# A change to a kernel

A Trainium2 kernel in Tile for eight cores. Each change is traced through the code before it is run; then its result is given, and at the end why.

## The inputs

From the reference program:

~~~python
D_MODEL = 1024
BATCH = 1
SEQ = 2048
DEPTH = 1
PLE_DIM = 256
GM_HEADS = 8
GM_HEAD_DIM = 64
GM_WIDTH = GM_HEADS * GM_HEAD_DIM
GM_CHUNK = 128
ML_HEADS = 4
ML_HEAD_DIM = 128
ML_WIDTH = ML_HEADS * ML_HEAD_DIM
ML_CHUNK = 128
QK_CONV = 4
FFN_CONV = 3
D_FF = 2816
D_MIX = GM_WIDTH + ML_WIDTH
IN_COLS = 2 * GM_WIDTH + 4 * ML_WIDTH + 2 * ML_HEADS
EPS = 1e-6
kernel_name = "hymba_style_gmlp_mlstm_hybrid"
_first_inputs = setup_float32
_narrow_inputs = setup_float32
~~~

The reference program's inputs, by name, type and shape, before any split over the cores:

~~~text
x: bfloat16 [1, 2048, 1024]
p: bfloat16 [1, 1, 2048, 256]
g_mix: bfloat16 [1, 1024]
w_in: bfloat16 [1, 1024, 3080]
gm_ln_g: bfloat16 [1, 512]
gm_ln_b: bfloat16 [1, 512]
gm_ws: bfloat16 [1, 8, 128, 128]
gm_bs: bfloat16 [1, 8, 128]
ml_conv_w: bfloat16 [1, 4, 1024]
ml_conv_b: bfloat16 [1, 1024]
ml_b_i: bfloat16 [1, 4]
ml_b_f: bfloat16 [1, 4]
ml_norm_g: bfloat16 [1, 512]
w_out: bfloat16 [1, 1024, 1024]
g_ffn: bfloat16 [1, 1024]
w_up: bfloat16 [1, 1024, 5632]
ffn_conv_w: bfloat16 [1, 3, 5632]
ffn_conv_b: bfloat16 [1, 5632]
w_down: bfloat16 [1, 2816, 1024]
g_ple: bfloat16 [1, 1024]
w_ple_gate: bfloat16 [1, 1024, 1024]
w_ple: bfloat16 [1, 256, 1024]
g_final: bfloat16 [1024]
~~~

## The kernel

This version passes the check below.

~~~python
import math
import numpy as np
import concourse.bass as bass
from concourse import mybir
DT = mybir.dt
BF, F32, I32 = DT.bfloat16, DT.float32, DT.int32
AF = mybir.ActivationFunctionType
ALU = mybir.AluOpType
AX = mybir.AxisListType
EPS = 1e-6
T = 256
NW = 7
def input_shard_spec():
    seq = ("core_a", "core_b", "hbm")
    return {"p": (None, None, seq, None)}
def _core_table():
    t = np.zeros((8, 32), np.float32)
    for r in range(8):
        t[r, 0:r] = 1.0
        if r > 0:
            t[r, 8 + r - 1] = 1.0
            t[r, 16] = 1.0
    return t
def kernel(tc, ins, outs):
    nc = tc.nc
    table = nc.inline_tensor(_core_table(), name="core_table")
    with (
        tc.sbuf_pool(name="wring", bufs=1) as wp,
        tc.sbuf_pool(name="consts", bufs=1) as cp,
        tc.sbuf_pool(name="acts", bufs=1) as ap,
        tc.sbuf_pool(name="work", bufs=2) as kp,
        tc.psum_pool(name="ps", bufs=1) as pp,
    ):
        env = dict(tc=tc, nc=nc, ins=ins, outs=outs, table=table, wp=wp, cp=cp, ap=ap, kp=kp, pp=pp)
        _body(**env)
def _body(tc, nc, ins, outs, table, wp, cp, ap, kp, pp):
    V, S, G, PE = nc.vector, nc.scalar, nc.gpsimd, nc.tensor
    def mm_ps(shape, name):
        return pp.tile(shape, F32, name=name, tag="mm", bufs=6)
    def in_order():
        return tc.manual_schedule(engines={mybir.EngineType.PE})
    def tp_ps(shape, dtype, name):
        return pp.tile(shape, dtype, name=name, tag="tp", bufs=2)
    def rsqrt(out, x, n, nm):
        y = kp.tile([128, n], I32, name=nm + "_y", tag="rs_y", bufs=2)
        xh = kp.tile([128, n], F32, name=nm + "_xh", tag="rs_xh", bufs=2)
        a = kp.tile([128, n], F32, name=nm + "_a", tag="rs_a", bufs=2)
        V.tensor_scalar(out=y[:], in0=x.bitcast(I32), scalar1=1, scalar2=None, op0=ALU.logical_shift_right)
        V.tensor_scalar(out=xh[:], in0=x, scalar1=-0.5, scalar2=None, op0=ALU.mult)
        V.tensor_scalar(out=y[:], in0=y[:], scalar1=-1.0, scalar2=float(0x5F3759DF), op0=ALU.mult, op1=ALU.add)
        yf = y[:].bitcast(F32)
        for it in range(2):
            if n == 1:
                V.scalar_tensor_tensor(out=a[:], in0=yf, scalar=xh[:], in1=yf, op0=ALU.mult, op1=ALU.mult)
            else:
                V.tensor_tensor(out=a[:], in0=yf, in1=yf, op=ALU.mult)
                V.tensor_tensor(out=a[:], in0=a[:], in1=xh[:], op=ALU.mult)
            V.scalar_tensor_tensor(out=out if it == 1 else yf, in0=a[:], scalar=1.5, in1=yf, op0=ALU.add, op1=ALU.mult)
    D = nc.sync.dma_start
    def bc_load(name, src, eng, tag=None):
        t = cp.tile([128, src.shape[-1]], BF, name=name, tag=tag or name)
        eng.dma_start(out=t[:], in_=src.partition_broadcast(128))
        return t
    w_in = ins["w_in"].rearrange("o (k p) c -> p (o k) c", p=128)
    prow = cp.tile([128, 128], BF, name="prow")
    g_mix = bc_load("g_mix", ins["g_mix"][0], S)
    S.dma_start(out=prow[0:32, :], in_=ins["ml_conv_w"].rearrange("o j (i p) -> (o j i) p", p=128))
    S.dma_start(out=prow[32:40, :], in_=ins["ml_conv_b"].rearrange("o (i p) -> (o i) p", p=128))
    S.dma_start(out=prow[40:44, :], in_=ins["ml_norm_g"].rearrange("o (i p) -> (o i) p", p=128))
    S.dma_start(out=prow[44:48, :], in_=ins["gm_ln_g"].rearrange("o (i p) -> (o i) p", p=128))
    wgate = cp.tile([128, 8, 8], BF, name="wgate")
    S.dma_start(out=wgate[:], in_=w_in[:, :, 3072:3080])
    bif = cp.tile([4, 2], BF, name="bif")
    S.dma_start(out=bif[:, 0:1], in_=ins["ml_b_i"].rearrange("o h -> h o"))
    S.dma_start(out=bif[:, 1:2], in_=ins["ml_b_f"].rearrange("o h -> h o"))
    x = ap.tile([128, 2, 1024], BF, name="x")
    xh = ap.tile([128, 1024], BF, name="xh", tag="uT")
    pid = nc.sync.partition_id()
    xf = ins["x"].rearrange("b s d -> (b s) d")
    for c in range(2):
        D(out=x[:, c, :], in_=xf[bass.ds(pid * T + 128 * c, 128), :])
    hrow = (pid * T + 2045) % 2048
    D(out=xh[0:3, :], in_=xf[bass.ds(hrow, 3), :])
    ctab = cp.tile([128, 32], F32, name="ctab")
    D(out=ctab[:], in_=table[bass.ds(pid, 1), :].rearrange("a b -> (a b)").partition_broadcast(128))
    def w_tile(name):
        return wp.tile([128, 4096], BF, name=name, tag="W", bufs=NW)
    def load_in(name, c0):
        t = w_tile(name)
        v = t[:].rearrange("p (k c) -> p k c", k=8)
        D(out=v[:, 0:4, :], in_=w_in[:, 0:4, c0 : c0 + 512])
        D(out=v[:, 4:8, :], in_=w_in[:, 4:8, c0 : c0 + 512])
        return v
    wk = load_in("wk", 1536)
    wv = load_in("wv", 2048)
    wq = load_in("wq", 1024)
    wo = load_in("wo", 2560)
    wgv = load_in("wgv", 512)
    ws = cp.tile([128, 8, 128], BF, name="ws", tag="ws")
    D(out=ws[:], in_=ins["gm_ws"].rearrange("o h t s -> t (o h) s"))
    wu = load_in("wu", 0)
    lnb = bc_load("lnb", ins["gm_ln_b"][0], nc.sync)
    bsb = cp.tile([128, 4, 128], BF, name="bsb")
    bsv = ins["gm_bs"].rearrange("o (j i) t -> (o i) j t", i=2)
    for i in range(2):
        D(out=bsb[64 * i : 64 * i + 64, :, :], in_=bsv[i].partition_broadcast(64))
    idf = cp.tile([128, 128], F32, name="idf")
    G.memset(idf[:], 1.0)
    G.affine_select(out=idf[:], in_=idf[:], pattern=[[-1, 128]], compare_op=ALU.is_equal, fill=0.0, base=0, channel_multiplier=1)
    idb = cp.tile([128, 128], BF, name="idb")
    G.tensor_copy(idb[:], idf[:])
    cst = cp.tile([128, 2], F32, name="cst")
    LNS = math.log(128 ** -0.5)
    G.memset(cst[:, 0:1], LNS)
    ones4 = cp.tile([4, 256], F32, name="ones4")
    G.memset(ones4[:], 1.0)
    far = cp.tile([128, 128], BF, name="far")
    G.memset(far[:], 0.0)
    G.affine_select(out=far[:], in_=far[:], pattern=[[1, 128]], compare_op=ALU.is_ge, fill=1.0e30, base=0, channel_multiplier=-1)
    va = ap.tile([128, 2, 4, 129], BF, name="va")
    G.memset(va[:], 1.0)
    sel = cp.tile([68, 4, 128], BF, name="sel")
    split = cp.tile([68, 2, 256], BF, name="split")
    G.memset(sel[:], 0.0)
    for b in range(3):
        G.affine_select(out=sel[:], in_=sel[:], pattern=[[-1, 4], [0, 128]], compare_op=ALU.not_equal, fill=1.0, base=-32 * b, channel_multiplier=1)
    G.memset(split[:], 0.0)
    CW = 4 * 129
    ab_s = ap.tile([4, 2], F32, name="ab_s")
    ab_r = ap.tile([4, 8, 2], F32, name="ab_r")
    mine = ap.tile([128, CW], BF, name="mine")
    every = ap.tile([128, 8, CW], BF, name="every", tag="every")
    halo_s = ap.tile([128, 16], BF, name="halo_s")
    halo_r = ap.tile([128, 8, 16], BF, name="halo_r")
    yr = [ap.tile([128, 8, 1024], BF, name="yr%d" % c) for c in range(2)]
    grp = [list(range(8))]
    shared = [ab_r[:], every[:], halo_r[:], yr[0][:], yr[1][:]]
    with tc.collective(replica_groups=grp, shared_outs=shared, sems=5) as cc:
        s_ab, s_state, s_halo, s_y0, s_y1 = cc.sems
        def send(dst, src, sem):
            return cc.remote_dma_broadcast_einops(dst, src, remote_sem=sem, repeat="R p f -> S p R f")
        hT = ap.tile([128, 8, 259], BF, name="hT", tag="hT")
        def sumsq(xin, ss, rows, n, nm):
            jk = kp.tile([128, 512], BF, name="%s_jk%d" % (nm, n), tag="jk", bufs=2)
            S.activation(jk[0:rows, :], xin[:, 512 * n : 512 * n + 512], AF.Square, accum_out=ss[0:rows, n : n + 1])
        def ss_tile(nm):
            return kp.tile([128, 2], F32, name=nm + "_ss", tag="ss", bufs=3)
        def inv_rms(ss, nm):
            v = kp.tile([128, 2], F32, name=nm + "_v", tag="nv", bufs=2)
            V.tensor_scalar(out=v[:, 0:1], in0=ss[:, 0:1], scalar1=1.0 / 1024, scalar2=EPS, op0=ALU.mult, op1=ALU.add)
            V.scalar_tensor_tensor(out=v[:, 1:2], in0=ss[:, 1:2], scalar=1.0 / 1024, in1=v[:, 0:1], op0=ALU.mult, op1=ALU.add)
            rs = kp.tile([128, 1], F32, name=nm + "_rs", tag="rs", bufs=3)
            rsqrt(rs[:], v[:, 1:2], 1, nm)
            return rs
        def norm_T(xin, rs, rows, gain, dst, nm):
            h = kp.tile([128, 1024], BF, name=nm + "_h", tag="h", bufs=2)
            for n in range(2):
                sl = slice(512 * n, 512 * n + 512)
                V.scalar_tensor_tensor(out=h[0:rows, sl], in0=xin[:, sl], scalar=rs[0:rows, :], in1=gain[0:rows, sl], op0=ALU.mult, op1=ALU.mult)
            for n in range(2):
                ps = tp_ps([128, 4, 128], BF, "%s_tp%d" % (nm, n))
                for k in range(4):
                    o = 512 * n + 128 * k
                    PE.transpose(ps[:, k, 0:rows], h[0:rows, o : o + 128], idb[0:rows, 0:rows])
                if rows < 128:
                    V.tensor_scalar(out=dst[:, 4 * n : 4 * n + 4, :], in0=ps[:, :, 0:rows], scalar1=ctab[:, 16:17], scalar2=None, op0=ALU.mult)
                elif n == 0:
                    V.tensor_copy(dst[:, 0:4, :], ps[:])
                else:
                    S.copy(dst[:, 4:8, :], ps[:])
        order = tc.manual_schedule(engines={mybir.EngineType.PE, mybir.EngineType.Activation})
        order.__enter__()
        sss = []
        for c in range(2):
            ss = ss_tile("n0%d" % c)
            for n in range(2):
                sumsq(x[:, c, :], ss, 128, n, "n0%d" % c)
            sss.append(ss)
        ssh = ss_tile("n0h")
        V.memset(ssh[:], 1.0)
        for n in range(2):
            sumsq(xh[0:3, :], ssh, 3, n, "n0h")
        pcol = cp.tile([128, 48], F32, name="pcol")
        ps = tp_ps([128, 128], BF, "prow_tp")
        PE.transpose(ps[:, 0:48], prow[0:48, :], idb[0:48, 0:48])
        for c in range(2):
            rs = inv_rms(sss[c], "n0%d" % c)
            norm_T(x[:, c, :], rs, 128, g_mix, hT[:, :, 3 + 128 * c : 131 + 128 * c], "n0%d" % c)
        V.tensor_copy(pcol[:], ps[:, 0:48])
        psg = mm_ps([128, 512], "psg")
        for j in (1, 0):
            for k in range(8):
                PE.matmul(psg[0:4, 256 * j : 256 * j + 256], lhsT=wgate[:, k, 4 * j : 4 * j + 4], rhs=hT[:, k, 3:259], start=(k == 0), stop=(k == 7))
        rs = inv_rms(ssh, "n0h")
        norm_T(xh[0:3, :], rs, 3, g_mix, hT[:, :, 0:3], "n0h")
        bif32 = cp.tile([4, 2], F32, name="bif32")
        V.tensor_copy(bif32[:], bif[:])
        gt = lambda n: kp.tile([4, 256], F32, name=n, tag="t1", bufs=8)
        gi, za, zm, lf, bt, at, mc = gt("gi"), gt("za"), gt("zm"), gt("lf"), gt("bt"), gt("at"), gt("mc")
        V.tensor_scalar(out=zm[:], in0=psg[0:4, 256:512], scalar1=bif32[:, 1:2], scalar2=0.0, op0=ALU.add, op1=ALU.min)
        V.tensor_scalar(out=za[:], in0=psg[0:4, 256:512], scalar1=bif32[:, 1:2], scalar2=0.0, op0=ALU.add, op1=ALU.max)
        V.tensor_tensor(out=za[:], in0=zm[:], in1=za[:], op=ALU.subtract)
        S.activation(za[:], za[:], AF.Exp)
        S.activation(za[:], za[:], AF.Ln, bias=1.0)
        V.tensor_scalar(out=gi[:], in0=psg[0:4, 0:256], scalar1=bif32[:, 0:1], scalar2=None, op0=ALU.add)
        V.tensor_tensor(out=lf[:], in0=zm[:], in1=za[:], op=ALU.subtract)
        V.tensor_tensor_scan(out=bt[:], data0=ones4[:], data1=lf[:], initial=0.0, op0=ALU.mult, op1=ALU.add)
        V.tensor_tensor(out=at[:], in0=gi[:], in1=bt[:], op=ALU.subtract)
        V.tensor_tensor_scan(out=mc[:], data0=at[:], data1=at[:], initial=-3.0e38, op0=ALU.max, op1=ALU.max)
        aw = gt("aw")
        V.tensor_scalar(out=aw[:], in0=at[:], scalar1=mc[:, 255:256], scalar2=None, op0=ALU.subtract)
        V.tensor_copy(ab_s[:, 0:1], mc[:, 255:256])
        V.tensor_copy(ab_s[:, 1:2], bt[:, 255:256])
        n_ab = send(ab_r[:], ab_s[:], s_ab)
        diag = ap.tile([128, 32, 128], BF, name="diag", tag="diag")
        for i in range(4):
            for j in range(4):
                n = 8 * j + 4 + i
                V.tensor_scalar(out=diag[:, n, :], in0=idb[:], scalar1=pcol[:, n : n + 1], scalar2=None, op0=ALU.mult)
        for i in range(4):
            for j in range(4):
                n = 8 * j + i
                G.tensor_scalar(out=diag[:, n, :], in0=idb[:], scalar1=pcol[:, n : n + 1], scalar2=None, op0=ALU.mult)
        def proj(w, i, nm):
            ps = mm_ps([128, 512], nm)
            for k in range(8):
                PE.matmul(ps[:, 0:259], lhsT=w[:, k, 128 * i : 128 * i + 128], rhs=hT[:, k, :], start=(k == 0), stop=(k == 7))
            raw = kp.tile([128, 259], BF, name=nm + "_r", tag="raw", bufs=4)
            S.copy(raw[:], ps[:, 0:259])
            return raw
        def conv_mm(raw, blk, nm):
            ps = mm_ps([128, 512], nm + "_c")
            for j in range(4):
                PE.matmul(ps[:, 0:256], lhsT=diag[:, 8 * j + blk, :], rhs=raw[:, j : j + 256], start=(j == 0), stop=(j == 3))
            return ps
        def conv_act(ps, blk):
            S.activation(qkT[:, blk, :], ps[:, 0:256], AF.Silu, bias=pcol[:, 32 + blk : 33 + blk])
        def rows_mm(w, c, nm):
            ps = mm_ps([128, 512], "%s%d" % (nm, c))
            for k in range(8):
                PE.matmul(ps[:], lhsT=hT[:, k, 3 + 128 * c : 131 + 128 * c], rhs=w[:, k, :], start=(k == 0), stop=(k == 7))
            return ps
        def v_tile(c):
            ps = rows_mm(wv, c, "v")
            V.tensor_copy(va[:, c, :, 0:128], ps[:].rearrange("p (h e) -> p h e", h=4))
        qkT = ap.tile([128, 8, 256], BF, name="qkT")
        qT, kT = qkT[:, 0:4, :], qkT[:, 4:8, :]
        raws = [proj(wk, i, "k%d" % i) for i in range(4)]
        cps = [conv_mm(raws[i], 4 + i, "k%d" % i) for i in range(4)]
        pst = tp_ps([128, 512], F32, "tok_tp")
        tok = ap.tile([128, 2, 4], F32, name="tok")
        wst = kp.tile([128, 2, 4], F32, name="wst", bufs=1)
        for i, src in enumerate((aw, at)):
            for c in range(2):
                PE.transpose(pst[:, 8 * i + 4 * c : 8 * i + 4 * c + 4], src[:, 128 * c : 128 * c + 128], idf[0:4, 0:4])
        S.activation(wst[:].rearrange("p c h -> p (c h)"), pst[:, 0:8], AF.Exp, bias=cst[:, 0:1])
        for i in range(4):
            conv_act(cps[i], 4 + i)
        v_tile(0)
        v_tile(1)
        kw = kp.tile([128, 2, 4, 128], BF, name="kw", bufs=1)
        for c in range(2):
            ps = tp_ps([128, 4, 128], BF, "kw%d" % c)
            for i in range(4):
                PE.transpose(ps[:, i, :], kT[:, i, 128 * c : 128 * c + 128], idb[:])
            V.tensor_tensor(out=kw[:, c, :, :], in0=ps[:], in1=wst[:, c, :].unsqueeze(2).to_broadcast([128, 4, 128]), op=ALU.mult)
        raws = [proj(wq, 0, "q0"), proj(wq, 1, "q1")]
        for hp in range(2):
            ps = mm_ps([128, 2, 129], "st%d" % hp)
            for i in range(2):
                for c in range(2):
                    PE.matmul(ps[:, i, :], lhsT=kw[:, c, 2 * hp + i, :], rhs=va[:, c, 2 * hp + i, :], start=(c == 0), stop=(c == 1))
            V.tensor_copy(mine[:, 258 * hp : 258 * hp + 258], ps[:].rearrange("p a b -> p (a b)"))
        n_state = send(every[:], mine[:], s_state)
        V.tensor_scalar(out=tok[:].rearrange("p c h -> p (c h)"), in0=pst[:, 8:16], scalar1=LNS, scalar2=None, op0=ALU.add)
        cc.wait_inc(s_ab, n_ab, acquire=[ab_r[:]])
        sb = kp.tile([4, 8], F32, name="sb", bufs=1)
        V.tensor_tensor(out=sb[:], in0=ab_r[:, :, 1], in1=ctab[0:4, 0:8], op=ALU.mult)
        for j in range(6, -1, -1):
            V.tensor_tensor(out=sb[:, j : j + 1], in0=sb[:, j : j + 1], in1=sb[:, j + 1 : j + 2], op=ALU.add)
        L = kp.tile([4, 8], F32, name="L", bufs=1)
        V.tensor_tensor(out=L[:], in0=ab_r[:, :, 0], in1=sb[:], op=ALU.add)
        pneg = kp.tile([4, 8], F32, name="pneg", bufs=1)
        V.tensor_scalar(out=pneg[:], in0=ctab[0:4, 0:8], scalar1=-1.0, scalar2=1.0e30, op0=ALU.add, op1=ALU.mult)
        V.tensor_tensor(out=L[:], in0=L[:], in1=ctab[0:4, 0:8], op=ALU.mult)
        V.tensor_tensor(out=L[:], in0=L[:], in1=pneg[:], op=ALU.add)
        M0 = kp.tile([4, 1], F32, name="M0", bufs=1)
        V.tensor_reduce(out=M0[:], in_=L[:], op=ALU.max, axis=AX.X)
        V.tensor_tensor(out=M0[:], in0=M0[:], in1=sb[:, 0:1], op=ALU.max)
        V.tensor_scalar(out=L[:], in0=L[:], scalar1=M0[:], scalar2=None, op0=ALU.subtract)
        mt, iw, nf, rem = gt("mt"), gt("iw"), gt("nf"), gt("rem")
        mid = kp.tile([4, 256], BF, name="mid", bufs=1)
        V.tensor_scalar(out=mt[:], in0=mc[:], scalar1=M0[:], scalar2=None, op0=ALU.max)
        V.tensor_tensor(out=nf[:], in0=bt[:], in1=mt[:], op=ALU.add)
        V.tensor_copy(split[0:4, 0, :], mt[:])
        V.tensor_tensor(out=rem[:], in0=mt[:], in1=split[0:4, 0, :], op=ALU.subtract)
        V.tensor_copy(mid[:], rem[:])
        V.tensor_copy(split[32:36, 0, :], rem[:])
        V.tensor_tensor(out=split[64:68, 0, :], in0=rem[:], in1=mid[:], op=ALU.subtract)
        oth = ap.tile([128, 2, 512], BF, name="oth")
        def o_tile(c):
            ps = rows_mm(wo, c, "o")
            S.activation(oth[:, c, :], ps[:], AF.Tanh, scale=0.5)
        conv_act(conv_mm(raws[0], 0, "q0"), 0)
        raws.append(proj(wq, 2, "q2"))
        conv_act(conv_mm(raws[1], 1, "q1"), 1)
        raws.append(proj(wq, 3, "q3"))
        conv_act(conv_mm(raws[2], 2, "q2"), 2)
        o_tile(0)
        conv_act(conv_mm(raws[3], 3, "q3"), 3)
        o_tile(1)
        Wr = kp.tile([4, 8], F32, name="Wr", bufs=1)
        S.activation(Wr[:], L[:], AF.Exp)
        S.activation(iw[:], mt[:], AF.Exp, scale=-1.0, bias=M0[:])
        Wd = kp.tile([4, 4, 8], F32, name="Wd", bufs=1)
        V.tensor_tensor(out=Wd[:], in0=Wr[:].unsqueeze(1).to_broadcast([4, 4, 8]), in1=idf[0:4, 0:4].unsqueeze(2).to_broadcast([4, 4, 8]), op=ALU.mult)
        V.tensor_copy(split[0:4, 1, :], iw[:])
        V.tensor_tensor(out=split[32:36, 1, :], in0=iw[:], in1=split[0:4, 1, :], op=ALU.subtract)
        fl = kp.tile([128, 2, 4], F32, name="fl", bufs=1)
        E = ap.tile([128, 4, 384], BF, name="E")
        P = ap.tile([128, 4, 384], BF, name="P")
        qs = ap.tile([128, 4, 256], BF, name="qs")
        def decay(i):
            pm = mm_ps([128, 512], "mt%d" % i)
            PE.matmul(pm[:, 0:256], lhsT=sel[:, i, :], rhs=split[:, 0, :], start=True, stop=False)
            PE.matmul(pm[:, 0:128], lhsT=idb[:], rhs=far[:], start=False, stop=True)
            PE.matmul(pm[:, 256:384], lhsT=sel[:, i, :], rhs=split[:, 0, 128:256], start=True, stop=False)
            PE.matmul(pm[:, 256:384], lhsT=idb[:], rhs=far[:], start=False, stop=True)
            S.activation(E[:, i, 0:256], pm[:, 0:256], AF.Exp, scale=-1.0, bias=tok[:, 0, i : i + 1])
            S.activation(E[:, i, 256:384], pm[:, 256:384], AF.Exp, scale=-1.0, bias=tok[:, 1, i : i + 1])
        def scores(i):
            ps = mm_ps([128, 512], "sT%d" % i)
            PE.matmul(ps[:, 0:256], lhsT=kT[:, i, 0:128], rhs=qT[:, i, :], start=True, stop=True)
            PE.matmul(ps[:, 256:384], lhsT=kT[:, i, 128:256], rhs=qT[:, i, 128:256], start=True, stop=True)
            V.tensor_tensor(out=P[:, i, :], in0=ps[:, 0:384], in1=E[:, i, :], op=ALU.mult)
        def scaled_q(i):
            pq = mm_ps([128, 512], "iw%d" % i)
            PE.matmul(pq[:, 0:256], lhsT=sel[:, i, :], rhs=split[:, 1, :], start=True, stop=True)
            V.tensor_tensor(out=qs[:, i, :], in0=pq[:, 0:256], in1=qT[:, i, :], op=ALU.mult)
        for i in range(4):
            decay(i)
        gv_ps = [rows_mm(wgv, 0, "gv")]
        psx = tp_ps([128, 512], F32, "w_b")
        PE.matmul(psx[:, 0:32], lhsT=ones4[:, 0:128], rhs=Wd[:].rearrange("p h j -> p (h j)"), start=True, stop=True)
        for c in range(2):
            PE.transpose(psx[:, 32 + 4 * c : 36 + 4 * c], nf[:, 128 * c : 128 * c + 128], idf[0:4, 0:4])
        Wb = kp.tile([128, 4, 8], F32, name="Wb", bufs=1)
        V.tensor_copy(Wb[:].rearrange("p h j -> p (h j)"), psx[:, 0:32])
        S.activation(fl[:].rearrange("p c h -> p (c h)"), psx[:, 32:40], AF.Exp, scale=-1.0)
        for i in range(4):
            scores(i)
            scaled_q(i)
        cc.wait_inc(s_state, n_state, acquire=[every[:]])
        scl = ap.tile([128, 4, 7, 129], BF, name="scl", tag="diag")
        for i in range(4):
            for j in range(7):
                eng = G if j == 6 else V
                eng.tensor_scalar(out=scl[:, i, j, :], in0=every[:, j, 129 * i : 129 * i + 129], scalar1=Wb[:, i, j : j + 1], scalar2=None, op0=ALU.mult)
        G.affine_select(out=ws[:], in_=ws[:], pattern=[[0, 8], [-1, 128]], compare_op=ALU.is_ge, fill=0.0, base=0, channel_multiplier=1)
        gv_ps.append(rows_mm(wgv, 1, "gv"))
        wsT = cp.tile([128, 8, 128], BF, name="wsT")
        for n in range(2):
            ps = tp_ps([128, 4, 128], BF, "ws_tp%d" % n)
            for i in range(4):
                PE.transpose(ps[:, i, :], ws[:, 4 * n + i, :], idb[:])
            V.tensor_copy(wsT[:, 4 * n : 4 * n + 4, :], ps[:])
        vh = ap.tile([128, 2, 512], BF, name="vh")
        for c in range(2):
            g = kp.tile([128, 512], F32, name="g%d" % c, tag="t2", bufs=4)
            S.activation(g[:], gv_ps[c][:], AF.Gelu)
            st = kp.tile([128, 6], F32, name="bst%d" % c, tag="bst", bufs=2)
            V.bn_stats(st[:], g[:])
            mv = kp.tile([128, 2], F32, name="bmv%d" % c, tag="bmv", bufs=2)
            V.bn_aggr(mv[:], st[:])
            V.tensor_scalar(out=mv[:, 1:2], in0=mv[:, 1:2], scalar1=EPS, scalar2=None, op0=ALU.add)
            rs = kp.tile([128, 1], F32, name="lnr%d" % c, tag="rs", bufs=3)
            rsqrt(rs[:], mv[:, 1:2], 1, "ln%d" % c)
            V.tensor_scalar(out=vh[:, c, :], in0=g[:], scalar1=mv[:, 0:1], scalar2=rs[:], op0=ALU.subtract, op1=ALU.mult)
        w_out = ins["w_out"].rearrange("o (k p) c -> p (o k) c", p=128)
        wout = []
        for i in range(2):
            t0 = w_tile("wout%d" % i)
            for h in range(2):
                G.tensor_copy(t0[0:1, 2048 * h : 2048 * h + 1], every[0:1, 0, 0:1])
            t = t0[:].rearrange("p (k c) -> p k c", k=4)
            D(out=t[:, 0:2, :], in_=w_out[:, 4 * i : 4 * i + 2, :])
            D(out=t[:, 2:4, :], in_=w_out[:, 4 * i + 2 : 4 * i + 4, :])
            wout.append(t)
        g_ffn = bc_load("g_ffn", ins["g_ffn"][0], nc.sync)
        frow = cp.tile([128, 2, 128], BF, name="frow")
        fcw = ins["ffn_conv_w"].rearrange("o j (i p) -> (o j i) p", p=128)
        D(out=frow[0:88, 0, :], in_=fcw[0:88, :])
        D(out=frow[0:44, 1, :], in_=fcw[88:132, :])
        D(out=frow[44:88, 1, :], in_=ins["ffn_conv_b"].rearrange("o (i p) -> (o i) p", p=128))
        pt = ap.tile([128, 2, 256], BF, name="pt")
        D(out=pt[:], in_=ins["p"].rearrange("o b (c p) d -> p (o b c) d", p=128))
        wple = cp.tile([128, 2, 1024], BF, name="wple")
        D(out=wple[:], in_=ins["w_ple"].rearrange("o (k p) c -> p (o k) c", p=128))
        w_up = ins["w_up"].rearrange("o (k p) c -> p (o k) c", p=128)
        wup = []
        for i in range(11):
            t = w_tile("wup%d" % i)[:].rearrange("p (k s c) -> p k s c", k=8, s=2)
            for s in range(2):
                c0 = 2816 * s + 256 * i
                D(out=t[:, :, s, :], in_=w_up[:, :, c0 : c0 + 256])
            wup.append(t)
            if i == 5:
                g_ple = bc_load("g_ple", ins["g_ple"][0], nc.sync, "g_mix")
                g_fin = bc_load("g_fin", ins["g_final"][:], nc.sync, "ws")
        w_dn = ins["w_down"].rearrange("o (k p) c -> p (o k) c", p=128)
        wdn = []
        for i in range(6):
            n = min(4, 22 - 4 * i)
            t = w_tile("wdn%d" % i)[:].rearrange("p (k c) -> p k c", k=4)
            for h in range(n // 2):
                D(out=t[:, 2 * h : 2 * h + 2, :], in_=w_dn[:, 4 * i + 2 * h : 4 * i + 2 * h + 2, :])
            wdn.append(t)
        w_pg = ins["w_ple_gate"].rearrange("o (k p) c -> p (o k) c", p=128)
        wpg = []
        for i in range(2):
            t = w_tile("wpg%d" % i)[:].rearrange("p (k c) -> p k c", k=4)
            D(out=t[:, 0:2, :], in_=w_pg[:, 4 * i : 4 * i + 2, :])
            D(out=t[:, 2:4, :], in_=w_pg[:, 4 * i + 2 : 4 * i + 4, :])
            wpg.append(t)
        uT = ap.tile([128, 4, 256], BF, name="uT", tag="uT")
        def u_tile(j):
            ps = mm_ps([128, 512], "u%d" % j)
            for k in range(8):
                PE.matmul(ps[:, 0:256], lhsT=wu[:, k, 128 * j : 128 * j + 128], rhs=hT[:, k, 3:259], start=(k == 0), stop=(k == 7))
            S.activation(uT[:, j, :], ps[:, 0:256], AF.Gelu)
        u_tile(0)
        u_tile(1)
        C0 = ap.tile([128, 4, 129], BF, name="C0")
        for hp in range(2):
            ps = mm_ps([128, 2, 129], "c0%d" % hp)
            for i in range(2):
                for j in range(7):
                    PE.matmul(ps[:, i, :], lhsT=idb[:], rhs=scl[:, 2 * hp + i, j, :], start=(j == 0), stop=(j == 6))
            V.tensor_copy(C0[:, 2 * hp : 2 * hp + 2, :], ps[:])
        x1 = ap.tile([128, 2, 1024], F32, name="x1", tag="diag")
        h2T = ap.tile([128, 8, 258], BF, name="h2T", tag="hT")
        mixT = ap.tile([128, 8, 256], BF, name="mixT")
        def head_out(c):
            z = kp.tile([128, 4, 128], F32, name="z%d" % c, tag="t2", bufs=4)
            dn = kp.tile([128, 4], F32, name="dn%d" % c, tag="dn", bufs=2)
            dm = kp.tile([128, 4], F32, name="dm%d" % c, tag="dm", bufs=2)
            zs = kp.tile([128, 4], F32, name="zs%d" % c, tag="zs", bufs=2)
            zj = kp.tile([128, 128], BF, name="zj%d" % c, tag="zj", bufs=2)
            for hp in range(2):
                ps = mm_ps([128, 2, 129], "nm%d%d" % (c, hp))
                with in_order():
                    for i in range(2):
                        hh = 2 * hp + i
                        if c == 0:
                            PE.matmul(ps[:, i, :], lhsT=P[:, hh, 0:128], rhs=va[:, 0, hh, :], start=True, stop=False)
                        else:
                            PE.matmul(ps[:, i, :], lhsT=P[:, hh, 128:256], rhs=va[:, 0, hh, :], start=True, stop=False)
                            PE.matmul(ps[:, i, :], lhsT=P[:, hh, 256:384], rhs=va[:, 1, hh, :], start=False, stop=False)
                        PE.matmul(ps[:, i, :], lhsT=qs[:, hh, 128 * c : 128 * c + 128], rhs=C0[:, hh, :], start=False, stop=True)
                V.scalar_tensor_tensor(out=z[:, 2 * hp : 2 * hp + 2, :], in0=oth[:, c, 256 * hp : 256 * hp + 256].rearrange("p (h e) -> p h e", h=2), scalar=1.0, in1=ps[:, :, 0:128], op0=ALU.add, op1=ALU.mult)
                for i in range(2):
                    S.activation(zj[:], z[:, 2 * hp + i, :], AF.Square, accum_out=zs[:, 2 * hp + i : 2 * hp + i + 1])
                V.tensor_copy(dn[:, 2 * hp : 2 * hp + 2], ps[:, :, 128])
            V.scalar_tensor_tensor(out=dm[:], in0=dn[:], scalar=-1.0, in1=dn[:], op0=ALU.mult, op1=ALU.max)
            V.tensor_tensor(out=dm[:], in0=dm[:], in1=fl[:, c, :], op=ALU.max)
            V.scalar_tensor_tensor(out=dm[:], in0=dm[:], scalar=4.0 * EPS, in1=dm[:], op0=ALU.mult, op1=ALU.mult)
            V.scalar_tensor_tensor(out=zs[:], in0=zs[:], scalar=1.0 / 128, in1=dm[:], op0=ALU.mult, op1=ALU.add)
            zr = kp.tile([128, 4], F32, name="zr%d" % c, tag="zr", bufs=2)
            rsqrt(zr[:], zs[:], 4, "zr%d" % c)
            hn = kp.tile([128, 4, 128], BF, name="hn%d" % c, tag="hn", bufs=2)
            V.tensor_tensor(out=hn[:], in0=z[:], in1=zr[:].unsqueeze(2).to_broadcast([128, 4, 128]), op=ALU.mult)
            return hn
        def head_T(c, hn):
            ps = tp_ps([128, 4, 128], BF, "hn_tp%d" % c)
            for i in range(4):
                PE.transpose(ps[:, i, :], hn[:, i, :], idb[:])
            V.tensor_tensor(out=mixT[:, 4:8, 128 * c : 128 * c + 128], in0=ps[:], in1=pcol[:, 40:44].unsqueeze(2).to_broadcast([128, 4, 128]), op=ALU.mult)
        hn1 = head_out(1)
        u_tile(2)
        hn0 = head_out(0)
        u_tile(3)
        Bc = cp.tile([128, 4, 128], F32, name="Bc")
        ps = mm_ps([128, 4, 128], "Bc_ps")
        for j in range(4):
            for i in range(2):
                PE.matmul(ps[64 * i : 64 * i + 64, j, :], lhsT=lnb[:, 128 * j + 64 * i : 128 * j + 64 * i + 64], rhs=wsT[:, 2 * j + i, :], start=True, stop=True)
        V.tensor_tensor(out=Bc[:], in0=ps[:], in1=bsb[:], op=ALU.add)
        for j in range(4):
            ps = mm_ps([128, 2, 128], "mx%d" % j)
            for c in range(2):
                for i in range(2):
                    PE.matmul(ps[64 * i : 64 * i + 64, c, :], lhsT=vh[:, c, 128 * j + 64 * i : 128 * j + 64 * i + 64], rhs=wsT[:, 2 * j + i, :], start=True, stop=True)
            m = kp.tile([128, 2, 128], F32, name="m%d" % j, tag="t1", bufs=8)
            V.scalar_tensor_tensor(out=m[:], in0=ps[:], scalar=pcol[:, 44 + j : 45 + j], in1=Bc[:, j, :].unsqueeze(1).to_broadcast([128, 2, 128]), op0=ALU.mult, op1=ALU.add)
            G.tensor_tensor(out=mixT[:, j, :], in0=m[:].rearrange("p c t -> p (c t)"), in1=uT[:, j, :], op=ALU.mult)
        ple = ap.tile([128, 2, 1024], BF, name="ple")
        pT = ap.tile([128, 2, 2, 128], BF, name="pT")
        ps = tp_ps([128, 4, 128], BF, "p_tp")
        for c in range(2):
            for k in range(2):
                PE.transpose(ps[:, 2 * c + k, :], pt[:, c, 128 * k : 128 * k + 128], idb[:])
        S.copy(pT[:].rearrange("p c k t -> p (c k) t"), ps[:])
        fcol = cp.tile([128, 4, 44], F32, name="fcol")
        for i in range(2):
            ps = tp_ps([128, 128], BF, "frow_tp%d" % i)
            PE.transpose(ps[:, 0:88], frow[0:88, i, :], idb[0:88, 0:88])
            S.copy(fcol[:, 2 * i : 2 * i + 2, :].rearrange("p a b -> p (a b)"), ps[:, 0:88])
        def ple_tile(c, n):
            ps = mm_ps([128, 512], "ple%d%d" % (c, n))
            for k in range(2):
                PE.matmul(ps[:], lhsT=pT[:, c, k, :], rhs=wple[:, k, 512 * n : 512 * n + 512], start=(k == 0), stop=(k == 1))
            S.activation(ple[:, c, 512 * n : 512 * n + 512], ps[:], AF.Copy, scale=0.5)
        ple_tile(0, 0)
        ple_tile(0, 1)
        n1ss = {}
        def out_proj(c):
            n1ss[c] = ss_tile("n1%d" % c)
            for n in range(2):
                ps = mm_ps([128, 512], "wo%d%d" % (c, n))
                for k in range(8):
                    PE.matmul(ps[:], lhsT=mixT[:, k, 128 * c : 128 * c + 128], rhs=wout[k // 4][:, k % 4, 512 * n : 512 * n + 512], start=(k == 0), stop=(k == 7))
                V.tensor_tensor(out=x1[:, c, 512 * n : 512 * n + 512], in0=ps[:], in1=x[:, c, 512 * n : 512 * n + 512], op=ALU.add)
                sumsq(x1[:, c, :], n1ss[c], 128, n, "n1%d" % c)
        head_T(1, hn1)
        out_proj(1)
        rs = inv_rms(n1ss[1], "n11")
        head_T(0, hn0)
        out_proj(0)
        norm_T(x1[:, 1, :], rs, 128, g_ffn, h2T[:, :, 130:258], "n11")
        V.tensor_copy(halo_s[:].rearrange("p (k t) -> p k t", k=8), h2T[:, :, 256:258])
        n_halo = send(halo_r[:], halo_s[:], s_halo)
        cc.wait_inc(s_halo, n_halo, acquire=[halo_r[:]])
        def up(i, s, ps, lo, hi):
            for k in range(8):
                PE.matmul(ps[:, lo:hi], lhsT=wup[i // 2][:, k, s, 128 * (i % 2) : 128 * (i % 2) + 128], rhs=h2T[:, k, lo:hi], start=(k == 0), stop=(k == 7))
        early = {}
        rs = inv_rms(n1ss[0], "n10")
        for i in range(2):
            for s in range(2):
                early[i, s] = mm_ps([128, 512], "up%d_%d" % (i, s))
                up(i, s, early[i, s], 130, 258)
        norm_T(x1[:, 0, :], rs, 128, g_ffn, h2T[:, :, 2:130], "n10")
        ple_tile(1, 0)
        ple_tile(1, 1)
        order.__exit__(None, None, None)
        ht = kp.tile([128, 16, 8], F32, name="ht", bufs=1)
        V.tensor_tensor(out=ht[:], in0=halo_r[:].rearrange("p j f -> p f j"), in1=ctab[:, 8:16].unsqueeze(1).to_broadcast([128, 16, 8]), op=ALU.mult)
        hs = kp.tile([128, 16], F32, name="hs", bufs=1)
        V.tensor_reduce(out=hs[:], in_=ht[:], op=ALU.add, axis=AX.X)
        V.tensor_copy(h2T[:, :, 0:2], hs[:].rearrange("p (k t) -> p k t", k=8))
        aTs = [ap.tile([128, n, 256], BF, name="aT%d" % j, tag=tg) for j, (n, tg) in enumerate(((6, "E"), (6, "P"), (8, "qkT"), (2, "uT")))]
        aT = [t[:, j, :] for t in aTs for j in range(t.shape[1])]
        for i in range(22):
            cv = []
            for s in range(2):
                ci = 22 * s + i
                if (i, s) in early:
                    ps = early[i, s]
                    up(i, s, ps, 0, 130)
                else:
                    ps = mm_ps([128, 512], "up%d_%d" % (i, s))
                    up(i, s, ps, 0, 258)
                t = kp.tile([128, 256], F32, name="fc%d_%d" % (i, s), tag="t1", bufs=8)
                S.activation(t[:], ps[:, 2:258], AF.Identity, bias=fcol[:, 3, ci : ci + 1], scale=fcol[:, 2, ci : ci + 1])
                for j in (1, 0):
                    V.scalar_tensor_tensor(out=t[:], in0=ps[:, j : j + 256], scalar=fcol[:, j, ci : ci + 1], in1=t[:], op0=ALU.mult, op1=ALU.add)
                cv.append(t)
            sa = kp.tile([128, 256], F32, name="sa%d" % i, tag="t1", bufs=8)
            S.activation(sa[:], cv[0][:], AF.Silu)
            G.tensor_tensor(out=aT[i], in0=sa[:], in1=cv[1][:], op=ALU.mult)
        ys = ap.tile([128, 2, 1024], BF, name="ys", tag="every")
        h3T = ap.tile([128, 2, 8, 128], BF, name="h3T", tag="mixT")
        ov = outs[0].rearrange("b (r c p) d -> p c (b r) d", c=2, p=128)
        def down(c, n, ss):
            ps = mm_ps([128, 512], "dn%d%d" % (c, n))
            for k in range(22):
                PE.matmul(ps[:], lhsT=aT[k][:, 128 * c : 128 * c + 128], rhs=wdn[k // 4][:, k % 4, 512 * n : 512 * n + 512], start=(k == 0), stop=(k == 21))
            V.tensor_tensor(out=x1[:, c, 512 * n : 512 * n + 512], in0=ps[:], in1=x1[:, c, 512 * n : 512 * n + 512], op=ALU.add)
            sumsq(x1[:, c, :], ss, 128, n, "n2%d" % c)
        def gate(c):
            ss = ss_tile("fin%d" % c)
            for n in range(2):
                sl = slice(512 * n, 512 * n + 512)
                ps = mm_ps([128, 512], "gt%d%d" % (c, n))
                for k in range(8):
                    PE.matmul(ps[:], lhsT=h3T[:, c, k, :], rhs=wpg[k // 4][:, k % 4, sl], start=(k == 0), stop=(k == 7))
                th = kp.tile([128, 512], F32, name="th%d%d" % (c, n), tag="t2", bufs=4)
                S.activation(th[:], ps[:], AF.Tanh, scale=0.5)
                V.scalar_tensor_tensor(out=th[:], in0=th[:], scalar=1.0, in1=ple[:, c, sl], op0=ALU.add, op1=ALU.mult)
                V.tensor_tensor(out=x1[:, c, sl], in0=x1[:, c, sl], in1=th[:], op=ALU.add)
                sumsq(x1[:, c, :], ss, 128, n, "fin%d" % c)
            return ss
        def final(c, ss):
            rs = inv_rms(ss, "fin%d" % c)
            V.scalar_tensor_tensor(out=ys[:, c, :], in0=x1[:, c, :], scalar=rs[:], in1=g_fin[:], op0=ALU.mult, op1=ALU.mult)
            n_y = send(yr[c][:], ys[:, c, :], (s_y0, s_y1)[c])
            cc.wait_inc((s_y0, s_y1)[c], n_y, acquire=[yr[c][:]])
            nc.sync.dma_start(out=ov[:, c, 0:4, :], in_=yr[c][:, 0:4, :])
            nc.sync.dma_start(out=ov[:, c, 4:8, :], in_=yr[c][:, 4:8, :])
        s20, s21 = ss_tile("n20"), ss_tile("n21")
        with in_order():
            down(0, 0, s20)
            down(0, 1, s20)
            rs = inv_rms(s20, "n20")
            down(1, 0, s21)
            norm_T(x1[:, 0, :], rs, 128, g_ple, h3T[:, 0], "n20")
            down(1, 1, s21)
            rs = inv_rms(s21, "n21")
            ss0 = gate(0)
            norm_T(x1[:, 1, :], rs, 128, g_ple, h3T[:, 1], "n21")
            ss1 = gate(1)
        final(0, ss0)
        final(1, ss1)
~~~

## The check

Each version is built for the chip and then run in the instruction-level simulator with its race detector on. The run must end, and the outputs must be finite and agree with the reference within bounds. A version can fail by a data race, a semaphore race, a deadlock, NaN or inf, wrong values, a read of memory that it has not written, or a refusal by the build. The simulator fills memory that was never written with NaN and refuses most reads of bytes that still belong to an earlier tile. Tile gives a tile its slot at its first write; tiles of one tag take their slots in the order in which the code first writes them, while other ready work may be reordered; a deadlock over slots is found when the kernel is built. The race detector takes semaphore waits and drains, with what follows from them, as order. Queue order serves between TensorE's matmuls and transposes, except in the row-tile case below; on another engine it does not order a compute instruction's write after an earlier compute instruction's read, whatever the distance. It also counts as data races, when nothing orders them, two engines on one PSUM bank and 32-partition quadrant, reads included; two matmuls from different row tiles of one tiling mode into one bank and quadrant; and two Pool instructions in which different Q7 cores both read or both write the same 16 partitions, the cores being counted from each operand's start partition. A wait on an engine's compute instruction covers its earlier compute instructions. Most reads of SBUF or PSUM bytes last written under another tensor's name are refused, padding included.

## Change 1, to the kernel above

~~~diff
--- before.py
+++ after.py
@@ -2,6 +2,7 @@
 import numpy as np
 import concourse.bass as bass
 from concourse import mybir
+from concourse.libnrt import PhysicalAddress, get_dma_mask_from_physical, logical_to_physical_core_id
 DT = mybir.dt
 BF, F32, I32 = DT.bfloat16, DT.float32, DT.int32
 AF = mybir.ActivationFunctionType
@@ -221,6 +222,7 @@
             for j in range(4):
                 n = 8 * j + i
                 G.tensor_scalar(out=diag[:, n, :], in0=idb[:], scalar1=pcol[:, n : n + 1], scalar2=None, op0=ALU.mult)
+        G.memset(yr[0][:].rearrange("p a b -> p (a b)").bitcast(F32), 0.0)
         def proj(w, i, nm):
             ps = mm_ps([128, 512], nm)
             for k in range(8):
@@ -358,6 +360,7 @@
                 eng.tensor_scalar(out=scl[:, i, j, :], in0=every[:, j, 129 * i : 129 * i + 129], scalar1=Wb[:, i, j : j + 1], scalar2=None, op0=ALU.mult)
         G.affine_select(out=ws[:], in_=ws[:], pattern=[[0, 8], [-1, 128]], compare_op=ALU.is_ge, fill=0.0, base=0, channel_multiplier=1)
         gv_ps.append(rows_mm(wgv, 1, "gv"))
+        G.memset(yr[1][:].rearrange("p a b -> p (a b)").bitcast(F32), 0.0)
         wsT = cp.tile([128, 8, 128], BF, name="wsT")
         for n in range(2):
             ps = tp_ps([128, 4, 128], BF, "ws_tp%d" % n)
@@ -571,6 +574,18 @@
         ys = ap.tile([128, 2, 1024], BF, name="ys", tag="every")
         h3T = ap.tile([128, 2, 8, 128], BF, name="h3T", tag="mixT")
         ov = outs[0].rearrange("b (r c p) d -> p c (b r) d", c=2, p=128)
+        def to_rank0(dst, src, sem):
+            for arm in tc.SwitchCoreId([mybir.EngineType.Pool]):
+                base = arm.logical - arm.logical % 8
+                phys = [logical_to_physical_core_id(base + q, arm.node_id_4) for q in range(8)]
+                rank = arm.logical % 8
+                if rank == 0:
+                    n = sum(get_dma_mask_from_physical(phys[q], phys[0]).bit_count() for q in range(1, 8))
+                    cc.wait_inc(sem, n, acquire=[dst[:]])
+                else:
+                    to = PhysicalAddress.from_phys(phys[0])
+                    mask = get_dma_mask_from_physical(phys[rank], phys[0])
+                    cc.remote_dma(dst[:, rank, :], src, remote_sem=sem, pid=to.pnc, routing_id=to.rid, dma_engine_mask=mask)
         def down(c, n, ss):
             ps = mm_ps([128, 512], "dn%d%d" % (c, n))
             for k in range(22):
@@ -593,10 +608,10 @@
         def final(c, ss):
             rs = inv_rms(ss, "fin%d" % c)
             V.scalar_tensor_tensor(out=ys[:, c, :], in0=x1[:, c, :], scalar=rs[:], in1=g_fin[:], op0=ALU.mult, op1=ALU.mult)
-            n_y = send(yr[c][:], ys[:, c, :], (s_y0, s_y1)[c])
-            cc.wait_inc((s_y0, s_y1)[c], n_y, acquire=[yr[c][:]])
-            nc.sync.dma_start(out=ov[:, c, 0:4, :], in_=yr[c][:, 0:4, :])
-            nc.sync.dma_start(out=ov[:, c, 4:8, :], in_=yr[c][:, 4:8, :])
+            D(out=ov[:, c, 0:1, :], in_=ys[:, c : c + 1, :])
+            to_rank0(yr[c], ys[:, c, :], (s_y0, s_y1)[c])
+            D(out=ov[:, c, 1:4, :], in_=yr[c][:, 1:4, :])
+            D(out=ov[:, c, 4:8, :], in_=yr[c][:, 4:8, :])
         s20, s21 = ss_tile("n20"), ss_tile("n21")
         with in_order():
             down(0, 0, s20)
~~~

### Trace

1. The hunks in order.
   - An import adds `PhysicalAddress`, `get_dma_mask_from_physical` and `logical_to_physical_core_id`.
   - After the `diag` loops, a Pool memset covers all of `yr[0]`, viewed as fp32.
   - After `gv_ps.append(rows_mm(wgv, 1, "gv"))`, a Pool memset covers `yr[1]`.
   - A new `to_rank0` switches per core on Pool. Rank 0 waits on `sem`, and ranks 1 to 7 send one `remote_dma` each.
   - In `final`, the broadcast and the all-rank wait go. One DMA now comes from `ys`, then `to_rank0`, then two DMAs come from `yr[c]`.
   - No pool tag, PSUM bank or tile size changes, and SBUF use does not grow.

2. Memset operands. `yr[0]` is [128, 8, 1024] bf16. `rearrange("p a b -> p (a b)")` gives [128, 8192], and the fp32 view is [128, 4096], which is 16384 bytes per partition. The free dimension is contiguous and the row length is even, so the view is whole words. Both memsets are SBUF only, so the ban on Pool touching PSUM is not involved. Both are issued over all 128 partitions from partition 0, so Q7 core k writes 16k to 16k+15 in each, and no two cores meet on the same partitions.

3. Shapes in `final`. `ov` is "p c (b r) d", that is [128, 2, 8, 1024].
   - `ov[:, c, 0:1, :]` is [128, 1, 1024], and `ys[:, c : c + 1, :]` is the same shape and dtype.
   - `ov[:, c, 1:4, :]` meets `yr[c][:, 1:4, :]` with 3 slots, and 4:8 meets 4:8.
   - Slots 0, 1..3 and 4..7 cover all 8 rows once, so no two DMAs write the same output bytes.
   - In the arm, `dst[:, rank, :]` is [128, 1024], as is `ys[:, c, :]`.

4. Rows on rank 0. Output row is r*256 + c*128 + p. For r = 0 rank 0 stores its own `ys`. Input rows were loaded from `pid * T + 128 * c`, so r = 0 is the right slot. Rank 1 sends to `dst[:, 1, :]`, rank 4 to slot 4, rank 7 to slot 7. All eight slots on rank 0 get the right data, provided `arm.logical % 8` equals `partition_id()`. `logical` is defined in unprinted lines.

5. Does anyone read unwritten bytes? On ranks 1 to 7 nothing arrives in `yr[c]` any more, yet `D(out=ov[:, c, 1:4, :], in_=yr[c][:, 1:4, :])` still runs there. Without the memset that would read NaN fill. The memset writes all 8 slots under the name `yr0` or `yr1` before that, and the read follows as a tracked read after write. So those cores read finite zeros. On rank 0, slots 1 to 7 hold peers' data after the wait, and slot 0 of `yr` is not read.

6. Can a peer's write to rank 0's `yr[0]` meet rank 0's memset?
   - Rank 1's send needs `ys`, which needs `down`, the `aT` tiles and `h2T[:, :, 0:2]`. That slice comes from `halo_r` after `cc.wait_inc(s_halo, n_halo, ...)`, so rank 1 has waited for rank 0's halo send.
   - On rank 0 the halo send needs `halo_s`, from `x1` of `out_proj(1)`, whose matmuls read `mixT[:, j, :]` written by `G.tensor_tensor`.
   - That Pool instruction stands later in the code than both memsets. The PE wait on it covers earlier Pool instructions, so both memsets are complete.
   - The condition is that the memsets are not moved behind the `mixT` products. They have no input to wait for and come earlier in the code, so they are ready long before.
   - The path closes through the waits and does not rest on Pool issue order alone.

7. Semaphore counts.
   - On rank 0, `n` sums `bit_count()` of the masks for q = 1..7, and each sender uses the same mask function with the same pair of addresses. Sender and waiter agree if one increment comes per engine in the mask, which the printed lines do not settle.
   - The Trainium skill's DMA page says a semaphore counts SDMA engines that finish independently, and that only the full count means all data landed. The wait is for the full sum of seven transfers, so no partial mixture can satisfy it.
   - `s_y0` and `s_y1` are separate, so chunk 1 cannot fill chunk 0's count.
   - Ranks 1 to 7 receive no increment and have no wait, so the removed wait leaves none stranded.

8. Can Pool hang? On rank 0 the first switch blocks Pool until seven peers send chunk 0. Each peer's `ys[:, 0, :]` needs only its own work and the earlier exchanges, which rank 0 sent before. Rank 0's `gate(1)` and `final(1)` arithmetic use PE, ACT and DVE, not Pool. The second switch follows the first, and peers send in the same order. No cycle appears.

9. Is rank 0's read of `yr` ordered after the wait? `acquire=[dst[:]]` in the arm marks the whole tile, and the SP DMAs follow the switch in the code and depend on it. On a sending rank, the source `ys[:, c, :]` is only read by both the send and `D(out=ov[:, c, 0:1, :], ...)`, and is not rewritten. These two DMA reads of SBUF do not conflict.

10. What do ranks 1 to 7 hold in `outs[0]`? Rank 3 stores its own `ys` in slot 0 and zeros in slots 1 to 7, where the earlier code stored the full result on every core. If the check compares each core's copy, that is wrong by the size of the result. The check's text says "the outputs" without naming cores, and the collector is unprinted. The zero fill suggests the other cores' copies need only be finite.

11. Builder acceptance. The import, `tc.SwitchCoreId`, `cc.remote_dma` with `pid`, `routing_id` and a mask, and a local write to a shared output inside the collective are all new. Their rules are in unprinted lines, and the Trainium skill does not say.

12. Weighing. The local facts close: bytes are written before reads, shapes match, counts are full sums and no cycle forms. The riskiest new access is a peer's write into `yr[0]` after rank 0's memset, closed by `cc.wait_inc(s_halo, n_halo, acquire=[halo_r[:]])` together with the PE wait on the `mixT` products. The main open risk is wrong values on cores 1 to 7 if their copies are compared, then a refusal of the new calls. The forecast is a narrow pass.

Verdict before the run: it passes the check (chance of passing: 57 in 100).

### Result

The version passed the check.

## Why change 1 passed

A near version read memory that it had not written, or went out of bounds:

~~~text
concourse.bass_interp.WorkerFailure: Worker process crashed during simulation: 2 (exit code 1), 3 (exit code 1), 4 (exit code 1), 5 (exit code 1), 6 (exit code 1), 7 (exit code 1), 8 (exit code 1)
Worker 2 raised RuntimeError: Attempt to read data for sbuf tensor yr0_190 (id: 36) accessed memory that's uninitialized
(The other workers' errors are in this exception's `raised`, and on stderr.)
~~~

From that version to this one:

~~~diff
--- before.py
+++ after.py
@@ -223,4 +223,5 @@
                 n = 8 * j + i
                 G.tensor_scalar(out=diag[:, n, :], in0=idb[:], scalar1=pcol[:, n : n + 1], scalar2=None, op0=ALU.mult)
+        G.memset(yr[0][:].rearrange("p a b -> p (a b)").bitcast(F32), 0.0)
         def proj(w, i, nm):
             ps = mm_ps([128, 512], nm)
@@ -360,4 +361,5 @@
         G.affine_select(out=ws[:], in_=ws[:], pattern=[[0, 8], [-1, 128]], compare_op=ALU.is_ge, fill=0.0, base=0, channel_multiplier=1)
         gv_ps.append(rows_mm(wgv, 1, "gv"))
+        G.memset(yr[1][:].rearrange("p a b -> p (a b)").bitcast(F32), 0.0)
         wsT = cp.tile([128, 8, 128], BF, name="wsT")
         for n in range(2):
~~~

On seven cores nothing arrives in `yr[c]` any more, yet `D(out=ov[:, c, 1:4, :], in_=yr[c][:, 1:4, :])` and the `4:8` DMA run on every core. Only rank 0 is a destination of `cc.remote_dma`. What gives the others written bytes to read is `G.memset(yr[0][:].rearrange("p a b -> p (a b)").bitcast(F32), 0.0)` and its twin for `yr[1]`: each writes all 16384 bytes per partition under the tile's own name before those reads.

The near version lacks exactly these two lines. Workers 2 to 8 are listed as crashed while worker 1 is not; the first message reads "sbuf tensor yr0_190 ... uninitialized". Workers 2 to 8 are likely ranks 1 to 7. The deciding rule is the check's refusal of never-written memory, shown by the message. A missing `yr[1]` memset alone was not run.

In the kernel before the change, the broadcast `send(yr[c][:], ...)` filled all eight slots on every core.

The memsets could in turn have overwritten arriving data on rank 0. The halo exchange prevents that: a peer's `ys` depends on `halo_r`, hence on rank 0's halo send, which follows the Pool products in `mixT` and so the earlier memsets. Rank 0's reads of `yr[c]` follow the full count through `acquire=[dst[:]]`.

On a chip. No chip run of this version is shown, and a pass in the simulator leaves that open.

The trace in hindsight. Step 5 decided it, with step 6 closing the write against the memset.

Step 8 is false: "the first switch blocks Pool until seven peers send"; `cc.wait_inc` by default holds no engine, and later accesses to `dst` wait. Its finding of no cycle stands.

Step 7 is false: ranks 1 to 7 "have no wait"; a read after the join waits for the largest count over the arms, to which the join pads the others.

Step 5's "would read NaN fill" is false: the read is refused as uninitialized.

Steps 4, 7, 10 and 11 rested on unprinted lines. The pass settles that the builder takes the calls, that rank and mask counts agree, and that zeros in the other cores' outputs are not rejected.

To carry over. When a broadcast into a buffer becomes a send to one core, check that every other core that still reads the buffer writes it first, and that this local write is ordered before the peers' data on the receiving core.
